# A change to a kernel

A Trainium2 kernel in raw Bass. Each change is traced through the code before it is run; then its result is given, and at the end why.

## The inputs

From the reference program:

~~~python
D_MODEL = 1024
BATCH = 1
SEQ = 256
DEPTH = 2
CTX_LEN = 256
GRID_W = 64
N_HEADS = 8
N_KV_HEADS = 2
HEAD_DIM = 64
ATTN_W = N_HEADS * HEAD_DIM
KV_W = N_KV_HEADS * HEAD_DIM
CONV_W = D_MODEL - ATTN_W
MIX_W = ATTN_W + CONV_W
IN_W = ATTN_W + 2 * KV_W + 2 * CONV_W
CONV_K = 31
D_FF = 2816
N_EXPERTS = 8
TOP_K = 2
Q_BLOCK = 128
ROPE_THETA = 10000.0
EPS = 1e-6
kernel_name = "hybrid_attn_conformer_moe_prefix_dit"
_drawn_inputs = setup_inputs
def setup_inputs(seed: int = 0) -> dict:
    key = jax.random.key(seed)
    ks = jax.random.split(key, 32)
    f32 = jnp.float32
    n_dense = (DEPTH + 1) // 2
    n_moe = DEPTH // 2
    def nrm(k, shape, scale):
        return jax.random.normal(k, shape, f32) * scale
    return dict(
        x=nrm(ks[0], (BATCH, SEQ, D_MODEL), 1.0),
        c=nrm(ks[1], (BATCH, D_MODEL), 1.0),
        ctx=nrm(ks[2], (BATCH, CTX_LEN, D_MODEL), 1.0),
        c_ctx=nrm(ks[3], (D_MODEL,), 1.0),
        w_ada=nrm(ks[4], (DEPTH, D_MODEL, 6 * D_MODEL), D_MODEL ** -0.5),
        b_ada=nrm(ks[5], (DEPTH, 6 * D_MODEL), 0.01),
        norm1_g=1.0 + nrm(ks[6], (DEPTH, D_MODEL), 0.01),
        w_in=nrm(ks[7], (DEPTH, D_MODEL, IN_W), D_MODEL ** -0.5),
        q_norm_g=1.0 + nrm(ks[8], (DEPTH, HEAD_DIM), 0.01),
        k_norm_g=1.0 + nrm(ks[9], (DEPTH, HEAD_DIM), 0.01),
        dw_w=nrm(ks[10], (DEPTH, CONV_K, CONV_W), CONV_K ** -0.5),
        dw_b=nrm(ks[11], (DEPTH, CONV_W), 0.01),
        conv_ln_g=1.0 + nrm(ks[12], (DEPTH, CONV_W), 0.01),
        conv_ln_b=nrm(ks[13], (DEPTH, CONV_W), 0.01),
        w_out=nrm(ks[14], (DEPTH, MIX_W, D_MODEL), MIX_W ** -0.5),
        norm2_g=1.0 + nrm(ks[15], (DEPTH, D_MODEL), 0.01),
        ffn_w1=nrm(ks[16], (n_dense, D_MODEL, D_FF), D_MODEL ** -0.5),
        ffn_w3=nrm(ks[17], (n_dense, D_MODEL, D_FF), D_MODEL ** -0.5),
        ffn_w2=nrm(ks[18], (n_dense, D_FF, D_MODEL), D_FF ** -0.5),
        router_w=nrm(ks[19], (n_moe, D_MODEL, N_EXPERTS), D_MODEL ** -0.5),
        router_b=nrm(ks[20], (n_moe, N_EXPERTS), 0.01),
        exp_w1=nrm(ks[21], (n_moe, N_EXPERTS, D_MODEL, D_FF), D_MODEL ** -0.5),
        exp_w3=nrm(ks[22], (n_moe, N_EXPERTS, D_MODEL, D_FF), D_MODEL ** -0.5),
        exp_w2=nrm(ks[23], (n_moe, N_EXPERTS, D_FF, D_MODEL), D_FF ** -0.5),
        final_g=1.0 + nrm(ks[24], (D_MODEL,), 0.01),
    )
def setup_inputs(seed=0):
    import zlib
    import numpy as np
    out = dict(_drawn_inputs(seed))
    spreads = {}
    factors = {'norm1_g': 8.0,
     'q_norm_g': 8.0,
     'k_norm_g': 8.0,
     'dw_b': 8.0,
     'conv_ln_g': 4.259,
     'conv_ln_b': 5.171,
     'router_b': 30.343,
     'final_g': 32.361,
     'norm2_g': 3.202}
    for name, (base, spread) in spreads.items():
        noise = np.random.default_rng([zlib.crc32(name.encode()), seed]).standard_normal(out[name].shape)
        drawn = base * np.exp(spread * noise) if base else spread * noise
        out[name] = __import__('jax').numpy.asarray(drawn.astype(out[name].dtype))
    for name, factor in factors.items():
        out[name] = (out[name] * factor).astype(out[name].dtype)
    return out
~~~

## The kernel

This version passes the check below. Parts that the changes do not touch are left out, as marked.

~~~python
from contextlib import ExitStack
import concourse.bass as bass
from concourse import mybir
ALU = mybir.AluOpType
ACT = mybir.ActivationFunctionType
F32 = mybir.dt.float32
F32R = mybir.dt.float32r
AX = mybir.AxisListType.X
P = 128
D = 1024
KT = D // P
S = 256
TT = 2 * S
HD = 64
# ... lines 15 to 71 left out
CONSTS = ["ident", "mean_d", "mean_head", "mean_conv", "rot", "halves", "before", "ones"]
# ... lines 73 to 79 left out
def backbone(nc, t, out):
    with ExitStack() as ctx:
        def sb(name, cols, rows=P):
            return ctx.enter_context(nc.sbuf_tensor(name, [rows, cols], F32))
        def sem(name):
            return ctx.enter_context(nc.semaphore(name))
# ... lines 86 to 92 left out
        xT = sb("xT", KT * TT)
        hT_base = nc.sbuf_base
        hT = sb("hT", KT * TT)
        hT_r = view("hT_halves", KT * TT, hT_base, 0)
# ... lines 97 to 101 left out
        vec1 = sb("vec1", 112)
        vec2 = sb("vec2", 60)
        dwt = sb("conv_weights", 248)
# ... lines 105 to 119 left out
        most = ctx.enter_context(nc.sbuf_tensor("most_tokens_of_an_expert", [P, 1], mybir.dt.int32))
        bank = [ctx.enter_context(nc.psum_tensor(f"bank{i}", [P, 512], F32)) for i in range(8)]
        xv = xT[:, :].rearrange("p (c t) -> p c t", c=KT)
        hv = hT[:, :].rearrange("p (c t) -> p c t", c=KT)
        xtok = hT[:, :].rearrange("p (n d) -> p n d", n=4)
# ... lines 125 to 127 left out
        ident = const("ident")
        cos, sin = con[:, COS:COS + S], con[:, SIN:SIN + S]
        qn = [scr[:, i * TT:(i + 1) * TT] for i in range(5)]
# ... lines 131 to 157 left out
        xT_r = view("xT_halves", KT * TT, xT_base, 0)
        sel_r = [xT_r[:, n * TT + S:(n + 1) * TT] for n in range(2)]
        sel = [sel_r[n].bitcast(F32) for n in range(2)]
        selT = [xT_r[0:C, (2 + i) * TT + S:(3 + i) * TT] for i in range(2)]
# ... lines 162 to 171 left out
        sq2 = scr[:, 0:KT * TT].rearrange("p (c t) -> p c t", c=KT)
# ... lines 173 to 179 left out
        x_hi = [slot_r[3 + k // 4][:, 4096 + k % 4 * TT:4096 + (k % 4 + 1) * TT] for k in range(KT)]
        mix_hi = [slot_r[3 - k // 4 * 2][:, 4096 + k % 4 * TT:4096 + (k % 4 + 1) * TT] for k in range(KT)]
        x_lo = [hT_r[:, k * TT:(k + 1) * TT] for k in range(KT)]
        cdiag = [scr[:, o + 1792 + i * P:o + 1792 + (i + 1) * P] for i in range(4)]
        names = ["sq1", "root",
                 "scaled1", "h1_ready",
                 "qk_sq", "qk_raw", "qk_stat", "roped",
                 "glu",
                 "conv_step", "sc_mm", "nb_ready", "exp_done", "prob_ready", "pt_mm", "pt_ready",
                 "pv_mm", "o_ready", "mix_ready",
                 "wo_mm", "x1", "sq2", "scaled2", "h2_ready"]
        once = {n: sem(n) for n in ["norm_mm", "norm_inv", "norm_spread", "ks_mm", "ks_ready", "v_mm", "v_ready", "conv3", "mean_mm",
# ... lines 192 to 199 stand in the diff
        hi_ready, lo_ready, y_part = sem("hi_ready"), sem("lo_ready"), sem("y_part")
        tok_mm, tok_ready, lg_mm, dm_ready, ed_ready, mask_ready, pos_mm, pos_ready = (
            sem(n) for n in ["tok_mm", "tok_ready", "lg_mm", "dm_ready", "ed_ready", "mask_ready",
                             "pos_mm", "pos_ready"])
        h2_late, gate_ready, final_in, lg_ready = sem("h2_late"), sem("gate_ready"), sem("final_in"), sem("lg_ready")
        unit_in = [sem(f"unit_in_{i}") for i in range(RAW)]
        unit_hi, unit_lo, unit_done = sem("unit_hi"), sem("unit_lo"), sem("unit_done")
        sel_ready, misc_mm, misc_act, misc_dve, tok_rest = (
            sem(n) for n in ["sel_ready", "misc_mm", "misc_act", "misc_dve", "tok_rest"])
        a_silu, a_tok, a_mm, a_thi, a_tlo = (sem(n) for n in ["a_silu", "a_tok", "a_mm", "a_thi", "a_tlo"])
        yt_ready, yh_ready, y_ready = sem("yt_ready"), sem("yh_ready"), sem("y_ready")
        xf, sqf, sumf, rootf, invf, outn, stored = (
            sem(n) for n in ["xf", "sqf", "sumf", "rootf", "invf", "outn", "stored"])
        mx_mm, mx_hi, mx_lo, hx_hi, hx_lo, h_ctx = (sem(n) for n in ["mx_mm", "mx_hi", "mx_lo", "hx_hi", "hx_lo", "h_ctx"])
        first_tap, q_root, q_inv, vT_ready = (
            sem(n) for n in ["first_tap", "q_root", "q_inv", "vT_ready"])
        norm_mm, norm_inv, norm_spread = once["norm_mm"], once["norm_inv"], once["norm_spread"]
        mod_mm, mod_row, mod_t, mod_done = sem("mod_mm"), sem("mod_row"), sem("mod_t"), sem("mod_done")
        filled = [sem(f"slot_filled_{s}") for s in range(SLOTS)]
        dve_chain = sem("dve_chain")
        most_ready = sem("most_ready")
        eps_ready = sem("eps_ready")
        def k_major(w, a, b):
            return w.rearrange("(k p) n -> p k n", p=P)[:, :, a:b]
        fills, slot_of = [], []
        def slot(n, k, w, at=0, halves=False):
            s = slot_of[n]
            a = at if halves else OFF[s] + at
            return (slot_r[s] if halves else ring)[:, a:a + k * w].rearrange("p (k n) -> p k n", k=k)
        def fill(parts, free, s):
            n = len(fills)
# ... lines 231 to 237 stand in the diff
        def units(l, i, s):
            F[l]["u"].append(fill([(KT, 256, 0, k_major(t["w_in"][l], 768 + 256 * i, 1024 + 256 * i)),
                                   (KT, 256, KT * 256, k_major(t["w_in"][l], 1280 + 256 * i, 1536 + 256 * i))],
                                  (L[l]["u_mm"], 2 * i + 2) if l else (mx_mm, 4 * i + 4), s))
# ... lines 242 to 250 stand in the diff
        ada(0, 1, 0, 2)
        ada(0, 1, 1, 3)
        units(0, 1, 0)
        heads(0, 1)
        ada(0, 1, 2, 2)
        ada(0, 1, 3, 3)
        for n in range(4):
# ... lines 258 to 267 stand in the diff
                            (f_mm, 4 * g + 4), g % STAGE) for g in range(NF // 2)]
        F[0]["w2"] = [fill([(2, D, 0, t["ffn_w2"][0][256 * g:256 * g + 256, :]
                             .rearrange("(k p) n -> p k n", p=P))],
                           (y_part, 2 * g + 2) if g < NF // 2 - 1 else (y_mm, KT),
                           (NF // 2 + g) % STAGE) for g in range(NF // 2)]
# ... lines 273 to 279 stand in the diff
        freed = []
        last = {}
        for n, (parts, free) in enumerate(fills):
            sl = slot_of[n]
            level[sl] += 16 * len(parts)
            landed.append(level[sl])
            if sl == STAGE and sl in last and last[sl] < F[0]["w2"][0] < n:
                freed.append((f_mm, 2 * NF))
            else:
                freed.append(fills[last[sl]][1] if sl in last else None)
# ... lines 290 to 293 left out
        h_hi = [stage[:, k * TT:(k + 1) * TT] for k in range(KT)]
        h_lo = [hT_r[:, k * TT:(k + 1) * TT] for k in range(KT)]
# ... lines 296 to 299 left out
        a_hi = [slot_r[1][:, 4096 + i * TT:4096 + (i + 1) * TT] for i in range(2)]
        a_lo = [scr_r[:, i * TT:(i + 1) * TT] for i in range(16)] + \
               [tail_r[:, i * TT:(i + 1) * TT] for i in range(6)]
        def piece(h, halves=False):
            n, half = divmod(h, 2)
            return slot(F[0]["w13"][n // 2], KT, 256, half * KT * 256, halves)[:, :, (n % 2) * P:(n % 2 + 1) * P]
        def f2_row(n, halves=False):
            return slot(F[0]["w2"][n // 2], 2, D, 0, halves)[:, n % 2, :]
# ... lines 308 to 313 left out
        def mixer_tile(w, halves=False):
            if w < V_TILE:
                c, half = divmod(w, 2)
                u = slot(F[0]["u"][c // 2], 2 * KT, 256, 0, halves)
                return u[:, half * KT:(half + 1) * KT, c % 2 * P:(c % 2 + 1) * P]
            if w < IN_TILES:
                at = 640 if w == V_TILE else 128 * QK_ORDER[w - V_TILE - 1]
                return slot(F[0]["qkv"], KT, 768, 0, halves)[:, :, at:at + P]
            j = w - IN_TILES
            return slot(F[0]["wo"][j // 4], KT, 512, 0, halves)[:, :, j % 4 * P:(j % 4 + 1) * P]
# ... lines 324 to 337 left out
        def tap_order(l):
# ... lines 339 to 344 left out
            for n, c in enumerate(order):
                steps.append((c, done[c] + 1, before.get(c)))
# ... lines 347 to 394 left out
            with eng.If(n > C):
                end(0, False)
                body(1)
                end(1, True)
            with eng.Else():
                end(0, True)
        block = ctx.enter_context(nc.Block())
# ... lines 402 to 408 stand in the diff
                for dst, src in parts:
                    sp.dma_start(dst, src).then_inc(filled[slot_of[n]], 16)
                if n == F[0]["qkv"]:
                    sp.dma_start(con[:, FIRST:], t["constants"][:, FIRST:]).then_inc(rest_in, 16)
                if n == F[0]["wo"][1]:
                    sp.dma_start(rw[:, :].rearrange("p (k e) -> p k e", k=KT),
                                 t["router_w"][0].rearrange("(k p) e -> p k e", p=P)).then_inc(vec_in, 16)
                    sp.dma_start(rb[:, :], t["router_b"][0:1, :].to_broadcast([P, NE])).then_inc(vec_in, 16)
            def load(v, dst, src):
                if v >= RAW:
                    sp.wait_ge(unit_done, v - RAW + 1)
                else:
                    sp.wait_ge(*fills[last[raw_at(v) // SLOT]][1])
                sp.dma_start(dst, src).then_inc(unit_in[v % RAW], 16)
# ... lines 423 to 445 left out
            def rows_stored(r, last):
                if last:
                    for n in range(2):
                        for half in range(2):
                            sp.wait_ge(outn, 2 * n + half + 1)
                            sp.dma_start(out[0, n * P:(n + 1) * P, half * 512:(half + 1) * 512],
                                         ftok[:, n, half, :]).then_inc(stored, 16)
            rounds(sp, expert_weights, rows_stored)
            sp.wait_ge(stored, 64)
        @block.tensor
# ... lines 456 to 468 stand in the diff
                pe.wait_ge(rows_in, 16 * 13)
                pe.wait_ge(xt_odd, 1)
                pe.transpose(bank[1][:, 0:96], rows[0:96, 0:P], ident[0:96, 0:96])
                pe.transpose(bank[1][:, 96:156], rows[0:60, P:2 * P], ident[0:60, 0:60])
                pe.transpose(bank[1][:, 156:280], rows[0:124, 2 * P:3 * P], ident[0:124, 0:124])
                pe.transpose(bank[1][:, 280:404], rows[0:124, 3 * P:4 * P], ident[0:124, 0:124]).then_inc(vec_mm, 1)
            first_bank = [2, 3, 6, 0]
            def first_modulation(n):
                arrived(pe, F[0]["ada"][0, n])
                w = slot(F[0]["ada"][0, n], KT, 512)
                for i_ in range(2):
                    for q in range(4):
                        k = 4 * i_ + q
                        i = mm(bank[first_bank[n]][32 * q:32 * q + 32, :], silu_c[:, 2 * k:2 * k + 32], w[:, k, :],
                               start=(i_ == 0), stop=(i_ == 1))
                i.then_inc(mod_mm, 1)
# ... lines 485 to 491 left out
            def modulate(l, b, n):
# ... lines 493 to 495 left out
                arrived(pe, F[l]["ada"][b, n])
                w = slot(F[l]["ada"][b, n], KT, 512)
# ... lines 498 to 502 left out
            def turn_modulation(l, b):
# ... lines 504 to 506 left out
                for n in range(4):
                    i = pe.transpose(bank[7][:, n * P:(n + 1) * P], mrow[turn % 2][:, n * P:(n + 1) * P], ident)
                i.then_inc(mod_t, 1)
            def norm_stat(sq, src, k, T):
                pe.wait_ge(sq, k + 1)
                for b in range(T // P):
                    i = mm(bank[4][32 * b:32 * b + 32, 0:P], const("mean_d")[:, 0:32], src[:, k, b * P:(b + 1) * P],
                           start=(k == 0), stop=(k == KT - 1))
                if k == KT - 1:
                    i.then_inc(norm_mm, 1)
            def norm_broadcast(number, T, ps=bank[5]):
                pe.wait_ge(norm_inv, number)
                for b in range(T // P):
                    i = mm(ps[:, b * P:(b + 1) * P], ident[0:T // 4, 32 * b:32 * b + 1].to_broadcast([T // 4, P]),
                           rstd[0:T // 4, 0:P], start=True, stop=True)
                i.then_inc(norm_spread, 1)
            for l in range(2):
                m = L[l]
# ... lines 525 to 544 stand in the diff
                def split_product(ps, w, k, x, first, last):
                    hi, lo = mixer_hi(w)[:, k, :], mixer_tile(w, True)[:, k, :]
                    mm(ps, hi, x[k], start=first, stop=False)
                    mm(ps, hi, x_lo[k], start=False, stop=False)
                    return mm(ps, lo, x[k], start=False, stop=last)
                def split_tile(w, ps):
                    pe.wait_ge(mx_lo, w + 1)
# ... lines 552 to 571 left out
                for c in range(NC if l else 0):
                    arrived(pe, F[l]["u"][c // 2])
                    w = slot(F[l]["u"][c // 2], 2 * KT, 256)
                    if c >= 2:
                        pe.wait_ge(m["glu"], c - 1)
                    for half in range(2):
                        for k in range(KT):
                            if c + half == 0:
                                pe.wait_ge(m["h1_ready"], k + 1)
                            i = mm(bank[2 * half + c % 2][:, 0:TQ],
                                   w[:, half * KT + k, (c % 2) * P:(c % 2 + 1) * P], hv[:, k, 0:TQ],
# ... lines 583 to 591 left out
                def v_rows(n):
                    for k in range(KT):
                        i = mm(bank[7 - l][:, n * P:(n + 1) * P], hv[:, k, n * P:(n + 1) * P],
                               slot(F[l]["qkv"], KT, 768)[:, k, 640:768], start=(k == 0), stop=(k == KT - 1))
                    return i
                if l:
                    arrived(pe, F[l]["qkv"])
                else:
                    pe.wait_ge(rest_in, 16)
                w = slot(F[l]["qkv"], KT, 768)
# ... lines 602 to 608 left out
                for i_ in range(7):
                    if l == 0 and i_ == 0:
                        split_tile(V_TILE, bank[4][:, :])
                    if i_ < 5:
                        j = QK_ORDER[i_]
                        T = TQ if j < 4 else TT
# ... lines 615 to 621 left out
                        else:
                            for k in range(KT):
                                i = mm(bank[i_ % 2][:, 0:T], w[:, k, j * P:(j + 1) * P], hv[:, k, 0:T],
                                       start=(k == 0), stop=(k == KT - 1))
                            i.then_inc(m["qk_mm"], 1)
                    if l == 0 and i_ == 0:
                        pe.wait_ge(vT_ready, 1)
                        for n in range(4):
                            i = pe.transpose(bank[4][:, n * P:(n + 1) * P], kswap[:, n * P:(n + 1) * P], ident)
# ... lines 631 to 635 left out
                    if 0 <= at < 5:
# ... lines 637 to 639 left out
                        else:
                            if at >= 2:
                                pe.wait_ge(q_root, 4 * l + at - 1)
                            for b in range(TQ // P):
                                q0 = 8 * QK_ORDER[at] + 2 * b
                                i = mm(bank[3][:, q0:q0 + 2], tmpA[at % 2][:, b * P:(b + 1) * P],
                                       const("mean_head")[:, 0:P:HD], start=True, stop=True)
# ... lines 647 to 689 left out
                def score(p):
# ... lines 691 to 697 left out
                    for hh in range(2):
                        key = qn[4] if c // 2 == hh else kswap
                        i = mm(bank[2 * (p % 2) + hh][:, 0:TT - k0 * P], qn[c][HD * hh:HD * hh + HD, q0:q0 + P],
                               key[HD * hh:HD * hh + HD, k0 * P:TT], start=True, stop=True)
                    i.then_inc(m["sc_mm"], 1)
                score(0)
                for st in range(len(U) + 2):
# ... lines 705 to 713 left out
                    if 0 <= p < len(U):
                        nk = 4 - U[p][2]
                        for hh in range(2):
# ... lines 717 to 722 left out
                            for kt in range(nk):
                                i = pe.transpose(bank[4 + hh][:, kt * P:(kt + 1) * P],
                                                 prob[2 * (p % 2) + hh][:, kt * P:(kt + 1) * P], ident)
# ... lines 726 to 742 left out
                    if 0 <= p < len(U):
# ... lines 744 to 749 left out
                        for kt in range(nk):
                            for hh in range(2):
                                i = mm(bank[6][HD * hh:HD * hh + HD, qt * P:(qt + 1) * P],
                                       vtok[:, k0 + kt, kv * HD:(kv + 1) * HD],
# ... lines 754 to 761 left out
                def out_tile(j, ks):
                    w = slot(F[l]["wo"][j // 4], KT, 512)
                    for k in ks:
                        if k >= NC and j == 0:
                            pe.wait_ge(m["mix_ready"], k - NC + 1)
                        i = mm(bank[j % 4][:, 0:TQ], w[:, k, (j % 4) * P:(j % 4 + 1) * P], hv[:, k, 0:TQ],
                               start=(k == 0), stop=(k == KT - 1))
                    return i
                def split_pair(j, ks):
                    for k in ks:
                        if j == 0:
                            pe.wait_ge(hx_lo, KT + k + 1)
                        for d in range(2):
                            i = split_product(bank[j + d][:, :], IN_TILES + j + d, k, mix_hi, k == 0, k == KT - 1)
                            if k == KT - 1:
                                i.then_inc(m["wo_mm"], 1)
                if l == 0:
                    norm_broadcast(2, TQ, bank[7])
# ... lines 780 to 784 left out
                    for j in range(4, KT):
# ... lines 786 to 789 left out
                        i.then_inc(m["wo_mm"], 1)
                else:
                    arrived(pe, F[l]["wo"][0])
                    for j in range(4):
                        out_tile(j, range(NC))
                    norm_broadcast(3 * l + 2, TQ, bank[7])
                    for j in range(4):
                        out_tile(j, range(NC, KT)).then_inc(m["wo_mm"], 1)
                    arrived(pe, F[l]["wo"][1])
                    for j in range(4, KT):
                        pe.wait_ge(m["x1"], ns * (j - 3))
                        out_tile(j, range(KT)).then_inc(m["wo_mm"], 1)
# ... lines 802 to 805 left out
                norm_broadcast(3 * l + 3, TQ)
# ... lines 807 to 809 left out
                if l == 0:
# ... lines 811 to 858 left out
                    for d in range(KT):
                        norm_stat(L[1]["sq1"], hv, d, TT)
            pe.wait_ge(vec_in, 16 * 2)
            for k in range(KT):
                if k < 6:
                    pe.wait_ge(L[1]["h2_ready"], k + 1)
                else:
                    pe.wait_ge(h2_late, k - 5)
                i = mm(bank[4][0:NE, 0:S], rw[:, k * NE:(k + 1) * NE], hv[:, k, 0:S], start=(k == 0), stop=(k == KT - 1))
            i.then_inc(lg_mm, 1)
            def rows_turned(b):
                for c in range(4):
                    k = (b // 2) * 4 + c
                    i = pe.transpose(bank[b][:, c * P:(c + 1) * P], hv[:, k, (b % 2) * P:(b % 2 + 1) * P], ident)
# ... lines 873 to 875 left out
            for n in range(2):
                i = pe.transpose(bank[6][:, n * NE:(n + 1) * NE], lgT[:, n * P:(n + 1) * P], ident[0:NE, 0:NE])
# ... lines 878 to 909 left out
            def slots_of_tokens(e, r):
# ... lines 911 to 913 left out
                for n in range(2):
                    pe.transpose(bank[7][0:C, n * P:(n + 1) * P], sel[n][:, own], ident)
# ... lines 916 to 926 left out
            def residual_rows(pr):
                half, n = divmod(pr, 2)
                pe.wait_ge(L[1]["x1"], KT)
                bank_free(("rows", pr))
                for c in range(4):
                    i = pe.transpose(bank[7][:, c * P:(c + 1) * P], xv[:, 4 * half + c, n * P:(n + 1) * P], ident)
                i.then_inc(misc_mm, 1)
            def gate_rows(half):
                bank_free(("gate", half))
                for c in range(4):
                    i = mm(bank[7][:, c * P:(c + 1) * P],
                           mods[1][:, 40 + 4 * half + c, 0:1].to_broadcast([P, P]), ident, start=True, stop=True)
                i.then_inc(misc_mm, 1)
            def experts(r):
                def turn(g):
                    pe.wait_ge(a_tok, NG * r + g + 1)
                    for q in range(TILES[g % CH]):
                        i = pe.transpose(bank[6][:, q * C:(q + 1) * C], act_tok[:, q * P:(q + 1) * P], ident)
# ... lines 945 to 1027 left out
        def _(act):
            act.dma_start(con[:, 0:FIRST], t["constants"][:, 0:FIRST]).then_inc(const_in, 16)
            act.dma_start(crows[0:8, :], t["c"].rearrange("b (a p) -> (b a) p", p=P)).then_inc(c_in, 16)
            act.dma_start(crows[8:16, :], t["c_ctx"].rearrange("(a p) -> a p", p=P)).then_inc(c_in, 16)
            act.dma_start(rows[0:48, 0:P], t["b_ada"][0].rearrange("(a p) -> a p", p=P)).then_inc(rows_in, 16)
            act.dma_start(rows[48:96, 0:P], t["b_ada"][1].rearrange("(a p) -> a p", p=P)).then_inc(rows_in, 16)
            at = 0
            for name, n in [("norm1_g", 16), ("norm2_g", 16), ("dw_b", 8), ("conv_ln_g", 8), ("conv_ln_b", 8)]:
                act.dma_start(rows[at:at + n, P:2 * P],
                              t[name].rearrange("l (a p) -> (l a) p", p=P)).then_inc(rows_in, 16)
                at += n
            for i, name in enumerate(["q_norm_g", "k_norm_g"]):
                for h in range(2):
                    act.dma_start(rows[at + 2 * i:at + 2 * i + 2, P + h * HD:P + (h + 1) * HD],
                                  t[name]).then_inc(rows_in, 16)
            for l in range(2):
                act.dma_start(rows[0:TAPS * NC, (2 + l) * P:(3 + l) * P],
                              t["dw_w"][l].rearrange("k (a p) -> (k a) p", p=P)).then_inc(rows_in, 16)
            f = act.activation
            def root_table(i):
                f(spare[0:1, i:i + 1], eps[0:1, 0:1], ACT.Sqrt)
            def norm_root(number, T, done, ps=bank[4]):
                act.wait_ge(norm_mm, number)
                f(rstd[0:T // 4, 0:P], ps[0:T // 4, 0:P], ACT.Sqrt, bias=eps[0:T // 4, 0:1]).then_inc(done, 1)
            def root(dst, bank_, T, stat, n, done):
                act.wait_ge(stat, n)
                f(dst[:, 0:T], bank_[:, 0:T], ACT.Sqrt, bias=eps[:, 0:1]).then_inc(done, 1)
            act.wait_ge(eps_ready, 1)
# ... lines 1056 to 1061 stand in the diff
            def first_rows(n):
                act.wait_ge(mod_mm, n + 1)
                f(mrow0[n], bank[[2, 3, 6, 0][n]][:, :], ACT.Copy).then_inc(mod_row, 1)
            def modulation_rows(l, b):
                turn = MOD_TURNS.index((l, b))
                act.wait_ge(mod_mm, 4 * turn + 4)
                if turn >= 3:
                    act.wait_ge(mod_t, turn - 1)
                f(mrow[turn % 2], bank[6][:, :], ACT.Copy).then_inc(mod_row, 1)
            def mixer_halves(w):
# ... lines 1072 to 1074 left out
                else:
                    act.wait_ge(mx_mm, IN_TILES)
                    act.wait_ge(mod_t, 5)
                    if w >= IN_TILES + 4:
                        act.wait_ge(L[0]["wo_mm"], w - IN_TILES - 3)
                if w in (0, 4):
                    arrived(act, F[0]["u"][w // 4])
                if w == V_TILE:
                    arrived(act, F[0]["qkv"])
                if w in (IN_TILES, IN_TILES + 4):
                    arrived(act, F[0]["wo"][(w - IN_TILES) // 4])
                f(mixer_hi(w), mixer_tile(w), ACT.Copy).then_inc(mx_hi, 1)
            def shift_halves():
                for c in range(KT):
                    act.wait_ge(L[0]["scaled1"], c + 1)
                    h = hv[:, c, 0:S]
                    f(h, h, ACT.Identity, bias=mods[0][:, c, 0:1], scale=gains[0][0][:, c, 0:1]
                      ).then_inc(L[0]["h1_ready"], 1)
                    act.wait_ge(L[0]["h1_ready"], c + 1)
                    act.wait_ge(h_ctx, c + 1)
                    f(x_hi[c], hv[:, c, :], ACT.Copy).then_inc(hx_hi, 1)
# ... lines 1096 to 1098 left out
            def shift(m, l, which, done, ready):
                for c in range(6 if which and l else KT):
                    act.wait_ge(m[done], c + 1)
                    for sg in ([0, 1] if which == 0 else [0] if l == 0 and c % 2 == 0 else segs[l]):
                        h = hv[:, c, sg * S:(sg + 1) * S]
# ... lines 1104 to 1106 left out
                    if which == 1 and l == 0:
                        act.wait_ge(m[ready], c + 1)
                        act.wait_ge(h_ctx, KT + c // 2 + 1)
                        f(h_hi[c], hv[:, c, :], ACT.Copy).then_inc(hi_ready, 1)
            def piece_halves(h):
                if h >= 4:
                    act.wait_ge(f_mm, h - 1)
                if h % 4 == 0:
                    arrived(act, F[0]["w13"][h // 4])
                f(piece_head(h), piece(h), ACT.Copy).then_inc(hi_ready, 1)
            def second_halves(n):
                if n >= 2:
                    act.wait_ge(y_part, n - 1)
                if n % 2 == 0:
                    arrived(act, F[0]["w2"][n // 2])
# ... lines 1122 to 1127 left out
                        act.wait_ge(unit_done, v - HIS + 1)
                    act.wait_ge(unit_in[v % RAW], 16 * (v // RAW + 1))
                    f(hi_unit(v), raw_unit(v), ACT.Copy).then_inc(unit_hi, 1)
            for l in range(2):
                m = L[l]
                ns = len(segs[l])
                TQ = ns * S
# ... lines 1135 to 1141 stand in the diff
                    elif c % 2:
                        act.wait_ge(xt_odd, c // 2 + 1)
                    f(hv[:, c, :], xv[:, c, :], ACT.Square).then_inc(m["sq1"], 1)
                norm_root(3 * l + 1, TT, m["root"])
                if l == 0:
                    for n in range(4):
                        first_rows(n)
                    act.wait_ge(vec_ready, 2)
# ... lines 1150 to 1154 left out
                def tap_of_bias(c):
                    act.wait_ge(m["glu"], c + 1)
                    f(acc[c][:, 0:TQ].rearrange("p (s t) -> p s t", s=ns), ypad[:, c, 0:ns, 0:S], ACT.Identity,
                      bias=vec2[:, 32 + 4 * l + c:33 + 4 * l + c],
                      scale=dwt[:, 124 * l + c:124 * l + c + 1]).then_inc(first_tap, 1)
                def conv_diagonal(k):
                    if k >= 4:
                        act.wait_ge(m["cd_mm"], k - 3)
                    f(cdiag[k % 4], ident, ACT.Copy, scale=dwt[:, 124 * l + 4 * k + 3:124 * l + 4 * k + 4]
# ... lines 1164 to 1182 left out
                for st in range(6):
                    if st < 5:
                        j = QK_ORDER[st]
                        T = TQ if j < 4 else TT
# ... lines 1187 to 1195 left out
                        f(qn[j][:, 0:T], bank[st % 2][:, 0:T], ACT.Copy,
                          scale=vec2[:, 56 + 2 * (j // 4) + l:57 + 2 * (j // 4) + l]).then_inc(m["qk_raw"], 1)
                    at = st - 1
                    if at == 0:
                        root(rstd, bank[2], TT, m["qk_stat"], 1, m["root"])
                    elif at > 0:
                        q0 = 8 * QK_ORDER[at]
                        act.wait_ge(m["qk_stat"], at + 1)
                        f(att[:, q0:q0 + TQ // HD], bank[3][:, q0:q0 + TQ // HD], ACT.Sqrt,
# ... lines 1205 to 1230 left out
                for st in range(len(U) + 3):
                    p = st - 3
                    if 0 <= p < len(U) and p % 2 == 1:
                        c, _, _, sg = U[p]
                        act.wait_ge(m["pv_mm"], p + 1)
                        f(hv[:, c, sg * S:(sg + 1) * S], bank[6][:, 0:S], ACT.Copy).then_inc(m["o_ready"], 1)
                        if l == 0 and sg:
                            act.wait_ge(m["o_ready"], p // 2 + 1)
                            f(mix_hi[c], hv[:, c, :], ACT.Copy).then_inc(hx_hi, 1)
                    if st < len(U):
                        n = TT - U[st][2] * P
# ... lines 1242 to 1250 left out
                    if 0 <= p < len(U):
                        n = TT - U[p][2] * P
# ... lines 1253 to 1265 left out
                for c in range(NC):
                    act.wait_ge(m["ln_scaled"], NC * l + c + 1)
                    f(hv[:, NC + c, 0:TQ], acc[c][:, 0:TQ], ACT.Silu,
                      bias=vec2[:, 48 + 4 * l + c:49 + 4 * l + c],
                      scale=vec2[:, 40 + 4 * l + c:41 + 4 * l + c]).then_inc(m["mix_ready"], 1)
                    if l == 0:
                        act.wait_ge(m["mix_ready"], c + 1)
                        f(mix_hi[NC + c], hv[:, NC + c, :], ACT.Copy).then_inc(hx_hi, 1)
# ... lines 1274 to 1277 left out
                root_table(2 * l + 1)
# ... lines 1279 to 1293 left out
                else:
                    act.wait_ge(m["wo_mm"], KT)
# ... lines 1296 to 1373 left out
            def last_rows(r, last):
# ... lines 1375 to 1377 left out
                root_table(4 + r)
# ... lines 1379 to 1391 left out
        def _(dve):
            chain = [0]
            def link(ins):
                chain[0] += 1
                ins.then_inc(dve_chain, 1)
                dve.wait_ge(dve_chain, chain[0])
            ts, tt, stt = dve.tensor_scalar, dve.tensor_tensor, dve.scalar_tensor_tensor
            link(dve.memset(silu_c[:, :], 0.0))
            dve.memset(eps[:, :], EPS).then_inc(eps_ready, 1)
            dve.wait_ge(vec_mm, 1)
            dve.tensor_copy(vec1[:, 96:112], bank[7][:, 0:16]).then_inc(vec_ready, 1)
            for c in range(1, KT, 2):
                dve.wait_ge(xt_mm, c + 1)
# ... lines 1405 to 1416 stand in the diff
            def scale(c, T, done):
                tt(hv[:, c, 0:T], xv[:, c, 0:T], bank[5][:, 0:T], ALU.mult).then_inc(done, 1)
            def residual(ps, l, c, gate, sg, done):
                x = xv[:, c, sg * S:(sg + 1) * S]
                stt(out=x, in0=ps[:, sg * S:(sg + 1) * S], scalar=mods[l][:, gate + c, sg:sg + 1],
                    in1=x, op0=ALU.mult, op1=ALU.add).then_inc(done, 1)
            def split_lo(v, end=UNITS):
# ... lines 1424 to 1429 left out
            def x_rest(k, hi):
                dve.wait_ge(hx_hi, k + 1)
                tt(x_lo[k % KT], hv[:, k % KT, :], hi[k % KT].bitcast(F32), ALU.subtract).then_inc(hx_lo, 1)
# ... lines 1433 to 1440 left out
            def modulation(l, b):
# ... lines 1442 to 1444 left out
                bias = vec1[:, l * 48 + lo:l * 48 + lo + 16].rearrange("p (m v) -> p m v", v=1).to_broadcast([P, 16, 2])
                ps = bank[7][:, :].rearrange("p (m q) -> p m q", q=32)[:, :, 0:2]
                i = tt(mods[l][:, lo:lo + 16, :], ps, bias, ALU.add)
                if b != 1:
                    link(i)
                    which, s0 = {0: (0, 8), 2: (1, 32)}[b]
                    g = vec2[:, 16 * which + 8 * l:16 * which + 8 * l + 8]
                    g = g.rearrange("p (m v) -> p m v", v=1).to_broadcast([P, KT, 2])
                    i = stt(out=gains[l][which], in0=mods[l][:, s0:s0 + 8, :], scalar=1.0, in1=g,
                            op0=ALU.add, op1=ALU.mult)
                i.then_inc(mod_done, 1)
                dve.wait_ge(mod_done, turn + 1)
            for l in range(2):
                m = L[l]
# ... lines 1459 to 1461 left out
                norm_invert(3 * l + 1, TT)
                if l == 0:
                    dve.wait_ge(xt_even, 4)
                    dve.wait_ge(xt_odd, 4)
                for c in range(KT):
                    scale(c, TT, m["scaled1"])
                if l == 1:
# ... lines 1469 to 1474 stand in the diff
                            dve.wait_ge(m["scaled1"], c + 1)
                            h = hv[:, c, S:TT]
                            ts(h, h, gains[0][0][:, c, 1:2], mods[0][:, c, 1:2], ALU.mult, ALU.add).then_inc(h_ctx, 1)
                        if c:
                            x_rest(c - 1, x_hi)
                        if c == 1:
# ... lines 1481 to 1483 left out
                def gated_unit(c):
# ... lines 1485 to 1487 left out
                    tt(ypad[:, c, 0:ns, PAD:PAD + S], a, b, ALU.mult).then_inc(m["glu"], 1)
                def conv():
                    for c, k, before in tap_order(l):
                        src = ypad[:, c, 0:ns, k:k + S]
                        dst = acc[c][:, 0:TQ].rearrange("p (s t) -> p s t", s=ns)
                        wk = dwt[:, 124 * l + 4 * k + c:124 * l + 4 * k + c + 1]
# ... lines 1494 to 1497 left out
                        i = stt(out=dst, in0=src, scalar=wk, in1=dst, op0=ALU.mult, op1=ALU.add)
# ... lines 1499 to 1515 left out
                def rope(at, ps):
# ... lines 1517 to 1523 left out
                    tt(tmpB[at % 2][:, 0:S], qn[j][:, 0:S], cos, ALU.mult)
                    dve.wait_ge(m["qk_rot"], 5 * l + at + 1)
                    link(tt(tmpB[at % 2][:, S:TT], ps[:, 0:S], sin, ALU.mult))
                    tt(qn[j][:, 0:S], tmpB[at % 2][:, 0:S], tmpB[at % 2][:, S:TT], ALU.add).then_inc(m["roped"], 1)
                dve.wait_ge(rest_in, 16)
                for st in range(6):
# ... lines 1530 to 1532 left out
                    if at == 0:
                        dve.wait_ge(m["root"], 2)
                        link(dve.reciprocal(rstd[:, :], rstd[:, :]))
                        dve.wait_ge(m["qk_raw"], 1)
                        tt(qn[4], qn[4], rstd, ALU.mult).then_inc(m["qk_norm"], 1)
                    elif at > 0:
                        q0 = 8 * QK_ORDER[at]
                        dve.wait_ge(q_root, 4 * l + at)
                        dve.reciprocal(att[:, q0:q0 + TQ // HD], att[:, q0:q0 + TQ // HD]).then_inc(q_inv, 1)
# ... lines 1542 to 1550 left out
                else:
                    dve.wait_ge(m["cd_mm"], TAPS)
                    ts(acc[3][:, 0:TQ], bank[7][:, 0:TQ], vec2[:, 35 + 4 * l:36 + 4 * l], None,
                       ALU.add).then_inc(m["conv3"], 1)
                U = pairs(l)
                for st in range(len(U) + 1):
                    if st < len(U):
                        n = TT - U[st][2] * P
                        dve.wait_ge(m["sc_mm"], st + 1)
                        for hh in range(2):
                            u = 2 * st + hh
                            link(dve.reduce_max(att[:, 32 + u:33 + u], bank[2 * (st % 2) + hh][:, 0:n], AX, negate=True))
# ... lines 1563 to 1565 left out
                        tt(top, top, att[:, q0:q0 + 2], ALU.mult).then_inc(m["nb_ready"], 1)
# ... lines 1567 to 1578 left out
                    if st:
                        n = TT - U[st - 1][2] * P
                        for hh in range(2):
                            u = 2 * (st - 1) + hh
                            dve.wait_ge(m["exp_done"], u + 1)
                            link(dve.reciprocal(att[:, 96 + u:97 + u], att[:, 64 + u:65 + u]))
                            pr = prob[2 * ((st - 1) % 2) + hh][:, 0:n]
                            ts(pr, pr, att[:, 96 + u:97 + u], None, ALU.mult).then_inc(m["prob_ready"], 1)
# ... lines 1587 to 1592 left out
                for c in range(NC):
                    dve.wait_ge(m["centred"], NC * l + c + 1)
                    tt(acc[c][:, 0:TQ], acc[c][:, 0:TQ], bank[7][:, 0:TQ], ALU.mult).then_inc(m["ln_scaled"], 1)
# ... lines 1596 to 1601 left out
                for c in range(KT):
                    dve.wait_ge(m["wo_mm"], c + 1)
# ... lines 1604 to 1613 left out
                for c in range(KT + 2):
                    if c < KT:
                        scale(c, TQ, m["scaled2"])
                    if l == 0 and c < KT and c % 2 == 0:
                        dve.wait_ge(m["scaled2"], c + 1)
                        h = hv[:, c, S:TT]
                        ts(h, h, gains[0][1][:, c, 1:2], mods[0][:, 24 + c, 1:2], ALU.mult, ALU.add).then_inc(h_ctx, 1)
                    if l == 1 and c >= KT:
                        dve.wait_ge(m["scaled2"], c - 1)
                        h = hv[:, c - 2, 0:TQ]
                        ts(h, h, gains[1][1][:, c - 2, 0:1], mods[1][:, 24 + c - 2, 0:1],
                           ALU.mult, ALU.add).then_inc(h2_late, 1)
                    if l == 0 and c >= 2:
                        dve.wait_ge(hi_ready, h_count(c - 2))
                        tt(h_lo[c - 2], hv[:, c - 2, :], h_hi[c - 2].bitcast(F32), ALU.subtract).then_inc(lo_ready, 1)
                if l == 0:
                    for n in range(NF):
# ... lines 1631 to 1639 left out
                        tt(aT[n], aT[n], bank[2 + n % 2][:, :], ALU.mult).then_inc(a_ready, 1)
# ... lines 1641 to 1662 left out
            link(tt(lg, bank[6][:, 0:2 * NE].rearrange("p (n e) -> p n e", n=2), both(rb[:, :]), ALU.add))
            link(dve.reduce_max(m1, lg, AX))
            link(tt(r1, lg, spread(m1), ALU.is_equal))
            link(tt(r1, r1, rev, ALU.mult))
            link(dve.reduce_max(q1, r1, AX))
            link(tt(s1, r1, spread(q1), ALU.is_equal))
            link(stt(out=lg2, in0=s1, scalar=-3e38, in1=lg, op0=ALU.mult, op1=ALU.add))
            link(dve.reduce_max(m2, lg2, AX))
            link(tt(r2, lg2, spread(m2), ALU.is_equal))
            link(tt(r2, r2, rev, ALU.mult))
            link(dve.reduce_max(q2, r2, AX))
            link(tt(s2, r2, spread(q2), ALU.is_equal))
# ... lines 1675 to 1677 left out
            link(ts(lg2, masks, -BIG, BIG, ALU.mult, ALU.add))
# ... lines 1679 to 1687 left out
            def gates():
                dve.wait_ge(ed_ready, 1)
                link(ts(den, ed, 1.0, None, ALU.add))
                link(dve.reciprocal(g1, den))
                link(tt(g2, ed, g1, ALU.mult))
                link(tt(t1, s1, spread(g1), ALU.mult))
                link(tt(r2, s2, spread(g2), ALU.mult))
                tt(cv.rearrange("p e n -> p n e"), r2, t1, ALU.add).then_inc(gate_ready, 1)
            def fullest():
                dve.wait_ge(pos_mm, 2)
                link(dve.reduce_max(den[:, 0:1], bank[4][:, 0:NE], AX))
                dve.tensor_copy(most[:, :], den[:, 0:1]).then_inc(most_ready, 1)
            def rows_scaled(e, r):
                dve.wait_ge(unit_done, UNITS * r + Y_UNIT[CH * e + CH - 1, 0] + 1)
                dve.wait_ge(misc_act, MISC_BEFORE["slots", e, r][0] + 1)
                for d in range(2):
                    stt(out=y_tok[:, d * 512:(d + 1) * 512].rearrange("p (a t) -> p a t", a=2),
                        in0=bank[4 + d][0:C, :].rearrange("p (a t) -> p a t", a=2), scalar=gate_col[:, e % 2:e % 2 + 1],
                        in1=gate_b[0:C, 2 * d:2 * d + 2, :], op0=ALU.mult, op1=ALU.mult).then_inc(yt_ready, 1)
# ... lines 1707 to 1716 left out
            def experts(r):
                def select(e):
# ... lines 1719 to 1723 left out
                    for n in range(2):
                        for i_ in (e, e + 1):
                            i = ts(sel_r[n][:, column(i_):column(i_) + C], iota, pv[:, i_, n:n + 1], None, ALU.is_equal)
                    i.then_inc(sel_ready, 1)
                def gated(g):
# ... lines 1729 to 1731 left out
                    tt(act_tok[:, 0:n], act_tok[:, 0:n], bank[2 * (g % 2) + 1][0:C, 0:n], ALU.mult).then_inc(a_tok, 1)
# ... lines 1733 to 1787 left out
            def last_rows(r, last):
# ... lines 1789 to 1792 left out
                if last:
# ... lines 1794 to 1800 left out
                    def rows_normalised(n):
                        dve.wait_ge(invf, n + 1)
                        for half in range(2):
                            row = ftok[:, n, half, :]
                            stt(out=row, in0=row, scalar=att[:, 8 + n:9 + n], in1=final_b[:, half * 512:(half + 1) * 512],
                                op0=ALU.mult, op1=ALU.mult).then_inc(outn, 1)
# ... lines 1807 to 1857 left out
~~~

## The check

Each version is built for the chip and then run in the instruction-level simulator with its race detector on. The run must end, and the outputs must be finite and agree with the reference within bounds. A version can fail by a data race, a semaphore race, a deadlock, NaN or inf, wrong values, a read of memory that it has not written, or a refusal by the build. The simulator fills memory that was never written with NaN and refuses most reads of bytes that still belong to an earlier tile.

## Change 1, to the kernel above

~~~diff
--- before.py
+++ after.py
@@ -192,8 +192,8 @@
                                  "u_mm", "u_sig", "qk_mm", "qk_norm", "qk_rot", "cd_ready", "cd_mm",
                                  "centred", "ln_sq", "ln_scaled"]}
         L = [{n: sem(f"{n}_{l}") for n in names} | once for l in range(2)]
-        const_in, rest_in, rows_in, c_in, x_in, vec_in = (
-            sem(n) for n in ["const_in", "rest_in", "rows_in", "c_in", "x_in", "vec_in"])
+        const_in, rest_in, rows_in, c_in, x_in, ctx_in, vec_in = (
+            sem(n) for n in ["const_in", "rest_in", "rows_in", "c_in", "x_in", "ctx_in", "vec_in"])
         vec_mm, vec_ready, xt_mm, xt_even, xt_odd, silu_ready = (
             sem(n) for n in ["vec_mm", "vec_ready", "xt_mm", "xt_even", "xt_odd", "silu_ready"])
         f_mm, f_silu, a_ready, y_mm, x2 = sem("f_mm"), sem("f_silu"), sem("a_ready"), sem("y_mm"), sem("x2")
@@ -231,7 +231,7 @@
             slot_of.append(s)
             fills.append(([(slot(n, k, w, at), src) for k, w, at, src in parts], free))
             return n
-        F = [{"ada": {}, "u": []}, {"ada": {}, "u": []}]
+        F = [{"ada": {}, "u": [], "wo": []}, {"ada": {}, "u": [], "wo": []}]
         def ada(l, b, n, s):
             F[l]["ada"][b, n] = fill([(KT, 512, 0, k_major(t["w_ada"][l], 512 * (4 * b + n), 512 * (4 * b + n + 1)))],
                                      (mod_mm, MOD_PIECES.index((l, b, n)) + 1), s)
@@ -242,9 +242,9 @@
         def heads(l, s_qkv):
             F[l]["qkv"] = fill([(KT, 768, 0, k_major(t["w_in"][l], 0, 768))],
                                (L[l]["v_mm"], 2) if l else (mx_mm, IN_TILES), s_qkv)
-        def out_projection(l, s):
-            F[l]["wo"] = [fill([(KT, 512, 0, k_major(t["w_out"][l], 512 * i, 512 * i + 512))],
-                               (L[l]["wo_mm"], 4 * i + 4), s[i]) for i in range(2)]
+        def out_projection(l, i, s):
+            F[l]["wo"].append(fill([(KT, 512, 0, k_major(t["w_out"][l], 512 * i, 512 * i + 512))],
+                                   (L[l]["wo_mm"], 4 * i + 4), s))
         for n in range(4):
             ada(0, 0, n, n)
         units(0, 0, 4)
@@ -258,10 +258,12 @@
             ada(0, 2, n, [4, 2, 3][n % 3])
         for n in range(8):
             ada(1, 1 + n // 4, n % 4, [2, 3, 4][n % 3])
+            if n == 3:
+                out_projection(0, 0, 0)
+        out_projection(0, 1, 1)
         ada(1, 0, 0, 4)
         ada(1, 0, 1, 2)
         ada(1, 0, 2, 3)
-        out_projection(0, [0, 1])
         ada(1, 0, 3, 4)
         F[0]["w13"] = [fill([(KT, 256, 0, k_major(t["ffn_w1"][0], 256 * g, 256 * g + 256)),
                              (KT, 256, KT * 256, k_major(t["ffn_w3"][0], 256 * g, 256 * g + 256))],
@@ -273,7 +275,8 @@
         units(1, 0, 2)
         units(1, 1, 3)
         heads(1, STAGE)
-        out_projection(1, [0, 1])
+        out_projection(1, 0, 0)
+        out_projection(1, 1, 1)
         assert len(fills) == MOE0
         level = [0] * SLOTS
         landed = []
@@ -402,7 +405,7 @@
         @block.sync
         def _(sp):
             sp.dma_start(xtok[:, 0:2, :], t["x"][0].rearrange("(n p) d -> p n d", p=P)).then_inc(x_in, 16)
-            sp.dma_start(xtok[:, 2:4, :], t["ctx"][0].rearrange("(n p) d -> p n d", p=P)).then_inc(x_in, 16)
+            sp.dma_start(xtok[:, 2:4, :], t["ctx"][0].rearrange("(n p) d -> p n d", p=P)).then_inc(ctx_in, 16)
             for n, (parts, free) in enumerate(fills):
                 if n >= SLOTS:
                     sp.wait_ge(*freed[n])
@@ -456,13 +459,18 @@
         def _(pe):
             mm = pe.matmul
             pe.wait_ge(const_in, 16)
+            pe.wait_ge(x_in, 16)
+            for c in range(KT - 1):
+                for n in range(2):
+                    pe.transpose(bank[c][:, n * P:(n + 1) * P], xtok[:, n, c * P:(c + 1) * P], ident)
             pe.wait_ge(c_in, 32)
             pe.transpose(bank[7][:, 0:16], crows[0:16, :], ident[0:16, 0:16]).then_inc(vec_mm, 1)
-            pe.wait_ge(x_in, 32)
+            pe.wait_ge(ctx_in, 16)
             for c in range(KT):
-                if c == 7:
+                if c == KT - 1:
                     pe.wait_ge(vec_ready, 1)
-                for n in range(4):
+                for n in range(4 if c == KT - 1 else 2):
+                    n = 3 - n
                     i = pe.transpose(bank[c][:, n * P:(n + 1) * P], xtok[:, n, c * P:(c + 1) * P], ident)
                 i.then_inc(xt_mm, 1)
             def vectors_turned():
@@ -525,20 +533,20 @@
                 ns = len(segs[l])
                 TQ = ns * S
                 if l == 0:
+                    for k in range(KT):
+                        norm_stat(m["sq1"], hv, k, TT)
                     pe.wait_ge(silu_ready, 2)
                     pe.wait_ge(xt_even, 4)
+                    pe.wait_ge(xt_odd, 4)
                     first_modulation(0)
-                    pe.wait_ge(xt_odd, 4)
+                    norm_broadcast(1, TT)
                     first_modulation(1)
                     vectors_turned()
-                    for k in range(KT):
-                        norm_stat(m["sq1"], hv, k, TT)
                     turn_first(0)
+                    first_modulation(2)
                     turn_first(1)
-                    first_modulation(2)
-                    norm_broadcast(1, TT)
+                    first_modulation(3)
                     turn_first(2)
-                    first_modulation(3)
                     turn_first(3)
                 else:
                     norm_broadcast(4, TT)
@@ -1056,6 +1064,7 @@
             act.wait_ge(vec_ready, 1)
             for v in range(2):
                 f(silu_cv[:, :, v], vec1[:, 96 + 8 * v:104 + 8 * v], ACT.Silu).then_inc(silu_ready, 1)
+            root_table(0)
             for c in range(0, KT, 2):
                 act.wait_ge(xt_mm, c + 1)
                 f(xv[:, c, :], bank[c][:, :], ACT.Copy).then_inc(xt_even, 1)
@@ -1135,7 +1144,8 @@
                 if l == 0:
                     act.wait_ge(xt_mm, KT)
                     act.wait_ge(xt_even, 4)
-                root_table(2 * l)
+                else:
+                    root_table(2)
                 for c in range(KT):
                     if l == 1:
                         act.wait_ge(x2, 2 * c + 2)
@@ -1405,12 +1415,6 @@
                 dve.tensor_copy(xv[:, c, :], bank[c][:, :]).then_inc(xt_odd, 1)
             dve.memset(ypad[:, :, :, 0:PAD], 0.0)
             link(dve.memset(ypad[:, :, :, PAD + S:], 0.0))
-            dve.wait_ge(vec_mm, 2)
-            dve.tensor_copy(vec1[:, 0:96], bank[1][:, 0:96])
-            link(dve.tensor_copy(vec2[:, :], bank[1][:, 96:156]))
-            ts(vec2[:, 56:58], vec2[:, 56:58], HD ** -0.5, None, ALU.mult)
-            dve.tensor_copy(dwt[:, :], bank[1][:, 156:404]).then_inc(vec_ready, 1)
-            dve.wait_ge(vec_ready, 2)
             def norm_invert(number, T):
                 dve.reciprocal(rstd[0:T // 4, 0:P], rstd[0:T // 4, 0:P]).then_inc(norm_inv, 1)
                 dve.wait_ge(norm_spread, number)
@@ -1469,6 +1473,12 @@
                     dve.memset(ypad[:, :, :, 0:PAD], 0.0)
                     link(dve.memset(ypad[:, :, :, PAD + S:], 0.0))
                 if l == 0:
+                    dve.wait_ge(vec_mm, 2)
+                    dve.tensor_copy(vec1[:, 0:96], bank[1][:, 0:96])
+                    link(dve.tensor_copy(vec2[:, :], bank[1][:, 96:156]))
+                    ts(vec2[:, 56:58], vec2[:, 56:58], HD ** -0.5, None, ALU.mult)
+                    dve.tensor_copy(dwt[:, :], bank[1][:, 156:404]).then_inc(vec_ready, 1)
+                    dve.wait_ge(vec_ready, 2)
                     modulation(0, 0)
                     for c in range(KT + 1):
                         if c < KT:
~~~

### Trace

1. The hunks in order.
- Semaphores: `ctx_in` is added.
- `F` gains `"wo": []` for both layers, and `out_projection(l, i, s)` appends one fill.
- Fill order: `out_projection(0, 0, 0)` comes after `ada(1, 1, 3, ...)`, and `out_projection(0, 1, 1)` after `ada(1, 2, 3, ...)`; both used to follow `ada(1, 0, 2, 3)`. Layer 1 makes its two calls back to back.
- SP: the ctx load increments `ctx_in`.
- PE start: x columns go to banks 0 to 6 before the `crows` transpose, and ctx columns after it.
- PE layer 0: `norm_stat` and `norm_broadcast(1, TT)` move up (banks 4 and 5), and the `xt_odd` wait moves up.
- ACT: `root_table(0)` moves before the even copies.
- DVE: the copies out of bank 1 to `vec1`, `vec2` and `dwt` move behind the layer 0 scales.

2. Loads. `x_in` gets 16 from one DMA and `ctx_in` 16 from the other. PE waits `x_in` 16 before reading `xtok[:, 0:2]` and `ctx_in` 16 before `xtok[:, 2:4]`. The Trainium skill says only the full 16 means a DMA has landed; each wait has its own semaphore and asks for all of it. No shared count remains.

3. First transposes. For c = 0 to 6 the first loop writes columns 0:256 of bank c with n = 0, 1. The second loop has two trips there, `n = 3 - n` giving 3, 2, so columns 256:512 are filled. For c = 7 there are four trips, n = 3, 2, 1, 0, which fill the bank. Could `xt_mm` fire before the early halves are in? The Trainium skill states that TensorE matmuls complete in program order, and a transpose is one; `xt_mm` = c + 1 therefore covers all four pieces. These transposes overwrite, so written bits cannot add old data.

4. Bank 7. `crows` goes to `bank[7][:, 0:16]`, and DVE copies it out and increments `vec_ready`. The c = 7 transposes still stand behind `pe.wait_ge(vec_ready, 1)`. The early loop is `range(KT - 1)`, so it never touches bank 7. Closed.

5. `norm_stat` on bank 4 now precedes PE's own `xt_even` wait. Can it overwrite chunk 4 before ACT copies it? `norm_stat` waits `sq1` >= 1. The first Square follows `act.wait_ge(xt_even, 4)` on ACT, and the copy of bank 4 is the third of those four increments. The chain copy, `xt_even` 4, Square, `sq1` 1, matmul orders it. The Squares overwrite `hT`, which held `xtok`, after `xt_mm` 8. For b = 0 to 3 the matmuls use different 32-row quadrants, so the four groups do not clear each other's bits.

6. `norm_broadcast(1, TT)` writes bank 5, which held odd chunk 5. `pe.wait_ge(xt_odd, 4)` now stands before it. Bank 3 (`first_modulation(1)`) is covered by the same wait, and banks 2, 6 and 0 by `xt_even` 4.

7. Does the new order form a cycle? ACT runs silu, even copies, Squares 1 to 8, `norm_root(1)`, then `first_rows(0..3)`. PE runs the eight `norm_stat` steps (`norm_mm` 1), `first_modulation(0)` (`mod_mm` 1), then waits `norm_inv` 1. DVE has finished the odd copies and no longer waits `vec_mm` 2 there; its reciprocal gives `norm_inv` 1. PE broadcasts (`norm_spread` 1), continues with `first_modulation(1)`, then `vectors_turned` (`vec_mm` 2). DVE scales eight chunks, then waits `vec_mm` 2. Had the old DVE wait stayed in front, it would hang; it moved. `rows_in` gets 2 + 5 + 4 + 2 = 13 DMAs, matching 16 * 13.

8. PE then runs `turn_first(0)`, `first_modulation(2)`, `turn_first(1)`, `first_modulation(3)`, and turns 2 and 3. ACT gives `mod_row` n + 1 after `mod_mm` n + 1. Each turn n follows modulation n, so the rows needed can always appear. The body of `turn_first` is left out, but no print of it changes.

9. Bank 1 is now read later by DVE. Who overwrites it next? `vectors_turned` wrote it after `xt_odd` 1, and the initial modulations use 2, 3, 6, 0. The layer 0 mixer tile loop is partly left out, yet its products read `x_hi`. ACT produces `x_hi` in `shift_halves`, after `act.wait_ge(vec_ready, 2)`. `vec_ready` reaches 2 only on the last DVE copy from bank 1, so a product with x is ordered after it.

10. Consumers of `vec1`, `vec2`, `dwt`: `modulation(0, 0)` comes after DVE's own `vec_ready` 2 wait, and the `ts` on `vec2` follows a link. The scales and `norm_invert` read none of the three. ACT keeps its wait on 2. The `vec1` columns 0:96 are disjoint from silu's 96:112.

11. `root_table(0)` reads `eps`, covered by `act.wait_ge(eps_ready, 1)`, and writes `spare[0:1, 0:1]`. The allocation of `spare` is left out, so an alias cannot be tested. The next sets needed are Copy and Square, then Sqrt; values do not change.

12. Fill slots. Slot 0 still gets ada(0,0,0), units(0,1), wo[0]; slot 1 gets ada(0,0,1), qkv, wo[1]. Slots 2, 3 and 4 keep their sequences: ada(1,1..2) uses 2,3,4,2,3,4,2,3, then 4,2,3,4 as before. Per-slot `landed` values and predecessors are therefore unchanged: wo[0] waits `mx_mm` 8, wo[1] `mx_mm` 14. The layer 1 projections are in the same order, and `n == F[0]["wo"][1]` still matches one fill.

13. SP now waits `mx_mm` 8 before issuing ada(1,2,*), and `mx_mm` 14 before ada(1,0,0..2). A cycle needs PE to consume ada(1,2,0) before tile 7 is done, or ada(1,0,0) before tile 13. ada(0,2,0) takes slot 4, after units(0,0), with `mx_mm` 4, so eight pieces of (0,2) and (1,1) still stand after tile 3 and before (1,2). PE's placement of those modulations is left out. Nothing printed puts (1,2) that early or (1,0) before the QK tiles. ACT also asks `mod_t` 5 only for output tiles, after tile 13; five turns fit turns 0 to 4 and exclude turn 5, (1,0). The printed evidence leans to no cycle.

14. Weighing. The riskiest new access is `norm_stat` on bank 4, closed by the `xt_even` 4 wait before the first Square; bank 1's later read is closed by `vec_ready` 2. What remains is a possible hang in the fill order, dependent on unprinted modulation positions, and the unseen placement of `spare`. The forecast is a pass.

Verdict before the run: it passes the check (chance of passing: 82 in 100).

### Result

The version passed the check. It also gave the right result on a Trainium2 chip.

## Why change 1 passed

A near version deadlocked:

~~~text
DeadlockException: Deadlock detected!
simulate(): machine quiescent with 47 timeline(s) still parked — deadlock:
  core 0 I-1386: parked on SemWait { wait: SyncWait { sync_type: semaphore, id: 101, ant_name: Some("norm_inv"), wait_mode: sem_ge_imm, wait_value: Some(1), wait_reg: None }, receive_overhead_ns: 29 }
  core 0 I-14380: parked on SemWait { wait: SyncWait { sync_type: semaphore, id: 244, ant_name: Some("mod_mm"), wait_mode: sem_ge_imm, wait_value: Some(2), wait_reg: None }, receive_overhead_ns: 8 }
[cut]
~~~

From that version to this one:

~~~diff
--- before.py
+++ after.py
@@ -1416,10 +1416,4 @@
             dve.memset(ypad[:, :, :, 0:PAD], 0.0)
             link(dve.memset(ypad[:, :, :, PAD + S:], 0.0))
-            dve.wait_ge(vec_mm, 2)
-            dve.tensor_copy(vec1[:, 0:96], bank[1][:, 0:96])
-            link(dve.tensor_copy(vec2[:, :], bank[1][:, 96:156]))
-            ts(vec2[:, 56:58], vec2[:, 56:58], HD ** -0.5, None, ALU.mult)
-            dve.tensor_copy(dwt[:, :], bank[1][:, 156:404]).then_inc(vec_ready, 1)
-            dve.wait_ge(vec_ready, 2)
             def norm_invert(number, T):
                 dve.reciprocal(rstd[0:T // 4, 0:P], rstd[0:T // 4, 0:P]).then_inc(norm_inv, 1)
@@ -1480,4 +1474,10 @@
                     link(dve.memset(ypad[:, :, :, PAD + S:], 0.0))
                 if l == 0:
+                    dve.wait_ge(vec_mm, 2)
+                    dve.tensor_copy(vec1[:, 0:96], bank[1][:, 0:96])
+                    link(dve.tensor_copy(vec2[:, :], bank[1][:, 96:156]))
+                    ts(vec2[:, 56:58], vec2[:, 56:58], HD ** -0.5, None, ALU.mult)
+                    dve.tensor_copy(dwt[:, :], bank[1][:, 156:404]).then_inc(vec_ready, 1)
+                    dve.wait_ge(vec_ready, 2)
                     modulation(0, 0)
                     for c in range(KT + 1):
~~~

The easiest break is a two-engine cycle in layer 0. PE now runs `norm_broadcast(1, TT)`, which begins with `pe.wait_ge(norm_inv, number)`, before `first_modulation(1)` and `vectors_turned()`. The latter ends in `.then_inc(vec_mm, 1)`, the increment that takes `vec_mm` to 2. DVE therefore has to reach `norm_invert(3 * l + 1, TT)` without needing that second count.

The near version kept `dve.wait_ge(vec_mm, 2)` before `norm_invert`. DVE then waited for PE's `vectors_turned()`, while PE waited for DVE's reciprocal. The message shows `norm_inv` parked at 1, which fits `norm_broadcast(1, TT)`. It also shows `mod_mm` parked at 2, likely ACT in `first_rows(1)`, starved because `first_modulation(1)` stands behind the broadcast. The `vec_mm` wait is not among the printed lines of the message, so naming it is an inference from the differing lines.

In this version `dve.wait_ge(vec_mm, 2)` stands after the eight `scale(c, TT, m["scaled1"])` calls. The scales need `xv` and bank 5, not `vec1`, `vec2` or `dwt`. Their first shown DVE consumer, `modulation(0, 0)`, still follows `dve.wait_ge(vec_ready, 2)`. Bank 1 keeps its vectors until then, since ACT passes its own `act.wait_ge(vec_ready, 2)` before making `x_hi` for the mixer products.

The deciding rule comes from the code: each engine's stream stops at a wait until its count arrives.

The trace in hindsight. The forecast was right, and its reasons close the real risk. Step 7 decided it: it walked PE, ACT and DVE together and noted that "Had the old DVE wait stayed in front, it would hang; it moved", which is the near version's deadlock. Step 9 closed the longer life of bank 1 and step 10 the moved constants.

Steps 8, 11 and 13 rested on left-out lines: the body of `turn_first`, the place of `spare`, and PE's placement of the later modulations. Step 13 also inferred the turn order, as `MOD_TURNS` is not printed. The passing run settles that the fill order makes no cycle in the simulator; the chip result was also right.

To carry over. When a PE wait for a DVE result is moved ahead of PE work that DVE itself waits for, walk both streams together and check that DVE's wait stands after the operation that releases PE, and that every reader of the delayed data still follows it.
